# A change to a kernel

A Trainium2 kernel in Tile for eight cores. Each change is traced through the code before it is run; then its result is given, and at the end why.

## The inputs

From the reference program:

~~~python
D_MODEL = 2048
BATCH = 1
SEQ = 256
DEPTH = 2
CHUNK = 64
QB = 128
HEAD_DIM = 64
A_HEADS = 16
A_KV_HEADS = 4
WINDOW = 128
WINDOW_CHUNKS = WINDOW // CHUNK
B_HEADS = 16
KV_RANK = 256
IDX_HEADS = 8
IDX_DIM = 64
TOPK_MAX = 256
C_HEADS = 16
C_HEAD_DIM = 128
NUM_BUCKETS = 32
MAX_DISTANCE = 128
D_FF = 5632
CONV_W = 3
EPS = 1e-6
N_EVEN = (DEPTH + 1) // 2
N_ODD = DEPTH // 2
EVEN_SPLITS = (A_HEADS * HEAD_DIM, A_KV_HEADS * HEAD_DIM, A_KV_HEADS * HEAD_DIM,
               B_HEADS * HEAD_DIM, KV_RANK, IDX_HEADS * IDX_DIM, IDX_DIM, IDX_HEADS)
EVEN_IN = sum(EVEN_SPLITS)
MIX_WIDTH_EVEN = (A_HEADS + B_HEADS) * HEAD_DIM
MIX_WIDTH_ODD = C_HEADS * C_HEAD_DIM
kernel_name = 'hybrid_chunk_causal_swa_dsa_stickbreak_convffn'
_drawn_inputs = setup_float32
def setup_float32(seed: int = 0) -> dict:
    key = jax.random.key(0)
    ks = jax.random.split(key, 21)
    D = D_MODEL
    def nrm(k, shape, scale):
        return jax.random.normal(k, shape, jnp.float32) * scale
    return {
        'x': nrm(ks[0], (BATCH, SEQ, D), 1.0),
        'c': nrm(ks[1], (BATCH, D), 1.0),
        'rel_bias': nrm(ks[2], (NUM_BUCKETS, A_HEADS + B_HEADS), 0.5),
        'ada_w': nrm(ks[3], (DEPTH, D, 6 * D), D ** -0.5),
        'ada_b': nrm(ks[4], (DEPTH, 6 * D), 0.02),
        'norm_mix_g': 1.0 + nrm(ks[5], (DEPTH, D), 0.02),
        'norm_ffn_g': 1.0 + nrm(ks[6], (DEPTH, D), 0.02),
        'ev_w_in': nrm(ks[7], (N_EVEN, D, EVEN_IN), D ** -0.5),
        'ev_kv_norm_g': 1.0 + nrm(ks[8], (N_EVEN, KV_RANK), 0.02),
        'ev_w_uk': nrm(ks[9], (N_EVEN, B_HEADS, HEAD_DIM, KV_RANK), KV_RANK ** -0.5),
        'ev_w_uv': nrm(ks[10], (N_EVEN, B_HEADS, KV_RANK, HEAD_DIM), KV_RANK ** -0.5),
        'ev_sinks': nrm(ks[11], (N_EVEN, A_HEADS), 0.5),
        'ev_w_out': nrm(ks[12], (N_EVEN, MIX_WIDTH_EVEN, D), MIX_WIDTH_EVEN ** -0.5),
        'od_w_in': nrm(ks[13], (N_ODD, D, 3 * MIX_WIDTH_ODD), D ** -0.5),
        'od_w_out': nrm(ks[14], (N_ODD, MIX_WIDTH_ODD, D), MIX_WIDTH_ODD ** -0.5),
        'ffn_w_up': nrm(ks[15], (DEPTH, D, 2 * D_FF), D ** -0.5),
        'ffn_conv_w': nrm(ks[16], (DEPTH, CONV_W, 2 * D_FF), CONV_W ** -0.5),
        'ffn_conv_b': nrm(ks[17], (DEPTH, 2 * D_FF), 0.02),
        'ffn_w_down': nrm(ks[18], (DEPTH, D_FF, D), D_FF ** -0.5),
        'final_g': 1.0 + nrm(ks[19], (D,), 0.02),
    }
def setup_float32(seed=0):
    import zlib
    import numpy as np
    out = dict(_drawn_inputs(seed))
    spreads = {}
    factors = {'norm_mix_g': 3.079,
     'norm_ffn_g': 3.011,
     'ev_kv_norm_g': 8.0,
     'ev_sinks': 64.0,
     'ffn_conv_b': 3.607,
     'final_g': 8.296}
    for name, (base, spread) in spreads.items():
        noise = np.random.default_rng([zlib.crc32(name.encode()), seed]).standard_normal(out[name].shape)
        drawn = base * np.exp(spread * noise) if base else spread * noise
        out[name] = __import__('jax').numpy.asarray(drawn.astype(out[name].dtype))
    for name, factor in factors.items():
        out[name] = (out[name] * factor).astype(out[name].dtype)
    return out
def setup_inputs():
    return {k: jnp.asarray(v).astype(jnp.bfloat16) for k, v in setup_float32(0).items()}
~~~

## The kernel

This version passes the check below. Parts that the changes do not touch are left out, as marked.

~~~python
import numpy as np
import ml_dtypes
from concourse import mybir, masks
import concourse.bass as bass
BF, F32, F16 = mybir.dt.bfloat16, mybir.dt.float32, mybir.dt.float16
AF = mybir.ActivationFunctionType
OP = mybir.AluOpType
AX = mybir.AxisListType
ET = mybir.EngineType
EPS = 1e-6
OFF = (0, 128, 320, 448, 576, 256)
NEG = -1e30
_RUNS = [(15, 165),
         (14, 27), (13, 18), (12, 14), (11, 9), (10, 7), (9, 4), (8, 4), (7, 1), (6, 1), (5, 1), (4, 1), (3, 1), (2, 1), (1, 1), (0, 1), (17, 1), (18, 1), (19, 1), (20, 1), (21, 1), (22, 1), (23, 1), (24, 4), (25, 4), (26, 7), (27, 9), (28, 14), (29, 18), (30, 27), (31, 38)]
_BUCKETS = [b for b, n in _RUNS for _ in range(n)]
def input_shard_spec():
    a = ("core_a", "core_b", "hbm")
    return {
        "x": (None, None, a),
        "norm_mix_g": (None, a), "norm_ffn_g": (None, a), "final_g": (a,),
        "ev_w_uk": (None, a, None, None), "ev_w_uv": (None, a, None, None), "ev_sinks": (None, a),
        "ev_w_out": (None, None, a), "od_w_out": (None, None, a),
        "ffn_w_down": (None, a, None),
    }
def _tables():
# ... lines 26 to 37 left out
    sel = np.tile(np.eye(32), (4, 1))
# ... lines 39 to 44 left out
    spread[:16] = np.tile(np.eye(16), (1, 8))
    sel = np.ascontiguousarray(np.concatenate([sel, pick.reshape(128, 32), spread], axis=1)).astype(np.float32)
    bf = lambda a: np.ascontiguousarray(a).astype(ml_dtypes.bfloat16)
    return bf(tab), bf(onehot), np.ascontiguousarray(valid), sel
def kernel(tc, ins, outs):
    nc = tc.nc
    V, S, T, G, SP = nc.vector, nc.scalar, nc.tensor, nc.gpsimd, nc.sync
# ... lines 52 to 56 left out
    with ExitStack() as es:
        P = es.enter_context(tc.sbuf_pool(name="p", bufs=1))
        W = es.enter_context(tc.sbuf_pool(name="w", bufs=1))
        A = es.enter_context(tc.sbuf_pool(name="a", bufs=2))
        PS = es.enter_context(tc.psum_pool(name="ps", bufs=1))
        def pt(shape, dt, name):
            return P.tile(shape, dt, name=name)
        def at(shape, dt, name, bufs=2):
            size = (4 if dt == F32 else 2) * int(np.prod(shape[1:]))
            for lim, n in ((512, 8), (1024, 8), (2048, 5)):
                if size <= lim and size > lim // 8:
                    t = A.tile([128, lim // 4], F32, name=name, tag=f"t{lim}", bufs=n)[0:shape[0]]
                    if dt != F32:
                        t = t.bitcast(dt)
                    t = t[:, 0:int(np.prod(shape[1:]))]
                    if len(shape) == 3:
                        t = t.rearrange("p (a b) -> p a b", a=shape[1])
                    return t
            return A.tile(shape, dt, name=name, tag=name, bufs=bufs)
        def ps(dt=F32, tag="mm", bufs=4, n=None):
            n = n or (512 if dt == F32 else 1024)
            return PS.tile([128, n], dt, name="ps_" + tag, tag=tag, bufs=bufs)
        def pss():
            return ps(tag="st", bufs=2)
        def psa(dt=F32):
            return ps(dt=dt, tag="at", bufs=2)
        es.enter_context(tc.manual_schedule(engines={ET.PE, ET.SP}))
        S.preload_act_table_set("natural_log_exp_and_others")
        recent = []
        ahead, split = [4], [1]
        small = []
        def one(dst, src):
            d = SP.dma_start(out=dst, in_=src)
            if len(recent) >= ahead[0]:
                tc.add_manual_dep(d.ins, recent[-ahead[0]].ins.name,
                                  mybir.DependencyInfo(mybir.DependencyClass.Sync, mybir.DependencyReason.DATA),
                                  reason="limit the loads in flight")
            recent.append(d)
            if small and len(recent) > 7:
                small.pop(0)()
        def wdma(dst, src, parts=2):
            parts = parts * split[0] if parts == 2 else parts
            n = dst.shape[1] // parts
            for i in range(parts):
                one(dst[:, n * i:n * i + n], src[:, n * i:n * i + n])
        def w4(shape, name, tag="w4"):
            return W.tile(shape, BF, name=name, tag=tag, bufs={"w4": 8, "ada": 4, "dn": 5}[tag])
        def wu(i, name):
            return W.tile([128, 8, (320, 384)[i]], BF, name=name, tag=f"wu{i}", bufs=4)
        busy = pt([128, 512], BF, "busy")
        V.memset(busy[:], 1.0)
        def warm(n):
            p = ps()
            for _ in range(n):
                T.matmul(p[:], busy[:, 0:128], busy[:], start=True, stop=True)
        pid = SP.partition_id()
        xin = pt([128, 2, 256], BF, "xin")
# ... lines 114 to 121 left out
        def later(dst, src):
            def go():
                with nc.allow_non_contiguous_dma(reason="small columns"):
                    SP.dma_start(out=dst, in_=src)
            small.append(go)
        S.dma_start(out=rows[12:14], in_=ins["norm_mix_g"][:, :])
        S.dma_start(out=rows[14:16], in_=ins["norm_ffn_g"][:, :])
# ... lines 129 to 154 left out
        ada_v = ins["ada_w"].rearrange("l (k p) (j f) -> p l k j f", p=128, j=6)
        def load_ada(l, j):
            ts = []
            for i in range(2):
                t = w4([128, 8, 256], f"ada{l}{j}{i}", "ada")
                wdma(t[:], ada_v[:, l, 8 * i:8 * i + 8, j, bass.ds(pid * 256, 256)])
                ts.append(t)
            return ts
        ada_t = {}
        for j in (1, 0):
            ada_t[0, j] = load_ada(0, j)
        win = ins["ev_w_in"][0].rearrange("(k p) f -> p k f", p=128)
        w_ix = pt([128, 2, 584], BF, "w_ix")
        wdma(w_ix[:], ins["ev_w_in"][0][bass.ds(pid * 256, 256), 2816:3400].rearrange("(k p) f -> p k f", p=128), parts=1)
        ahead[0] = 2
        w_cl = [w4([128, 8, 256], f"w_cl{i}") for i in range(2)]
        for i in range(2):
# ... lines 172 to 175 left out
        w_qb = w4([128, 16, 128], "w_qb")
        ahead[0] = 3
        wdma(w_qa[:], win[:, :, bass.ds(pid * 128, 128)], parts=4)
        wdma(w_kv[:, :, 0:64], win[:, :, bass.ds(kvg * 64 + 1024, 64)])
        wdma(w_kv[:, :, 64:128], win[:, :, bass.ds(kvg * 64 + 1280, 64)])
        wdma(w_qb[:], win[:, :, bass.ds(pid * 128 + 1536, 128)], parts=4)
        ahead[0] = 4
        def load_out(name, src):
            v = src.rearrange("(k p) f -> p k f", p=128)
            ts = []
            for i in range(2):
                t = w4([128, 8, 256], f"{name}{i}")
                wdma(t[:], v[:, 8 * i:8 * i + 8])
                ts.append(t)
            return ts
        up_v = ins["ffn_w_up"].rearrange("l (k p) (g f) -> p l k g f", p=128, g=2)
        def load_up(l, ps_=(0, 1)):
            ts = {}
            for i in ps_:
                c0, cn_ = ((0, 320), (320, 384))[i]
                for g in range(2):
                    for kc in range(2):
                        n = f"up{l}{i}{g}{kc}"
                        t = wu(i, n)
                        wdma(t[:], up_v[:, l, 8 * kc:8 * kc + 8, g, bass.ds(pid * 704 + c0, cn_)], parts=4)
                        ts[i, g, kc] = t
            return ts
        def up_w(up, g, k, c0, n):
            i = 0 if c0 < 320 else 1
            c0 -= 320 * i
            return up[i, g, k // 8][:, k % 8, c0:c0 + n]
        dn5 = pt([128, 2048], BF, "dn5")
        V.memset(dn5[64:128], 0.0)
        def load_down(l):
            ts = []
            for k in range(6):
                n = 128 if k < 5 else 64
                t = w4([128, 2048], f"dn{l}{k}", "dn") if k < 5 else dn5
                wdma(t[0:n], ins["ffn_w_down"][l, OFF[k]:OFF[k] + n])
                ts.append(t)
            return ts
        ada_t[0, 2] = load_ada(0, 2)
        w_out0 = load_out("wo", ins["ev_w_out"][0])
        ada_t[0, 4] = load_ada(0, 4)
        ada_t[0, 3] = load_ada(0, 3)
        up0 = load_up(0)
        dn0 = load_down(0)
        ada_t[0, 5] = load_ada(0, 5)
        for j in (1, 0):
            ada_t[1, j] = load_ada(1, j)
        identh = pt([128, 128], F16, "identh")
        V.tensor_copy(identh[:], ident)
# ... lines 228 to 237 left out
        def stt(out_, in0, scalar, in1, op0, op1):
            V.scalar_tensor_tensor(out=out_, in0=in0, scalar=scalar, in1=in1, op0=op0, op1=op1)
        HM = pt([128, 8, 2, 256], F16, "HM")
        HL = pt([128, 8, 2, 256], BF, "HL")
        HF = pt([128, 8, 2, 256], F16, "HF")
        FR = HL[:].rearrange("p a b f -> p (a b f)").rearrange("p (h c R f) -> p h c R f", h=2, c=2, R=8)
        FIN = HM[:].rearrange("p a b f -> p (a b f)").bitcast(BF).rearrange("p (h c R f) -> p h c R f", h=2, c=2, R=8)
        SSQ = pt([8, 4, 128], F32, "SSQ")
        WIP = pt([16, 8, 2, 8], F32, "WIP")
        MK = pt([128, 2, 256], BF, "MK")
        FS = pt([128, 2, 8, 1], F32, "FS")
        OB = pt([128, 2, 8, 2, 128], F16, "OB")
        OBv = [OB[:, h] for h in range(2)]
        QIP = OB[0:64].rearrange("p a b c d -> p (a b c d)").bitcast(F32).rearrange("p (R h b q) -> p R h b q", R=8, h=8, b=2)
        KIP = HL[0:64].rearrange("p a b f -> p (a b f)").bitcast(F32).rearrange("p (R k) -> p R k", R=8)
        groups = [list(range(8))]
        shared = [HM[:], HL[:], HF[:], OB[:], SSQ[:], WIP[:], MK[:], FS[:]]
        cc = es.enter_context(tc.collective(replica_groups=groups, shared_outs=shared, sems=44))
        used = [0]
        def bcast(dst, src, **kw):
            sem = cc.sems[used[0]]
            used[0] += 1
            cc.remote_dma_broadcast_einops(dst, src, remote_sem=sem, **kw)
            cc.wait_inc(sem, 16, acquire=[dst])
# ... lines 262 to 267 left out
        def norm_sq(hb, full=False):
            n = 256 if full else 128
            sl = slice(128 * hb, 128 * hb + n)
            sq = at([128, 2, n], F32 if full else BF, "sq")
            for ft in range(2):
                V.tensor_tensor(out=sq[:, ft], in0=x[:, ft, sl], in1=x[:, ft, sl], op=OP.mult)
            return sq
        def norm_ssq(sq, slot, full=False):
            n = 256 if full else 128
            p = pss()
            for ft in range(2):
                T.matmul(p[0:1, 0:n], ones1[:] if full else onesb[:], sq[:, ft], start=(ft == 0), stop=(ft == 1))
            r = at([1, n], F32, "ssqrow")
            V.tensor_copy(r, p[0:1, 0:n])
            dst = SSQ[:, slot:slot + n // 128].rearrange("p a b -> p (a b)")
            bcast(dst, r, repeat="R p f -> S (R p) f")
            return dst
        def rstd_bc(src, n):
            p = pss()
            T.matmul(p[:, 0:n], ones8[:], src, start=True, stop=True)
            rs = at([128, n], F32, "rs")
            S.activation(rs, p[:, 0:n], AF.Ln, bias=epst[:], scale=1.0 / 2048)
            S.activation(rs, rs, AF.Exp, scale=-0.5)
            return rs
        src = norm_ssq(norm_sq(0, True), 0, True)
        cols = pt([128, 2, 18], F32, "cols")
        pst = ps(dt=BF)
# ... lines 295 to 305 left out
        pc = pss()
        T.matmul(pc[:, 0:16], cf[:], identf[0:16, 0:16], start=True, stop=True)
        cact = pt([128, 16, 2], F16, "cact")
        V.tensor_copy(cact[:, :, 0], pc[:, 0:16])
        V.tensor_tensor(out=cact[:, :, 1], in0=pc[:, 0:16], in1=cact[:, :, 0], op=OP.subtract)
        mods = pt([128, 12, 2], F32, "mods")
        gsc = pt([128, 4, 2], F32, "gsc")
        def mod(l, j):
            mod_ev(l, j, mod_mm(l, j))
        def mod_mm(l, j):
            ts = ada_t[l, j]
            pm = pss()
            n = 2 if l == 0 and j < 2 else 1
            for ft in range(2):
                for k in range(16):
                    T.matmul(pm[:, n * ft:n * ft + n], ts[k // 8][:, k % 8, ft * 128:ft * 128 + 128], cact[:, k, 0:n],
                             start=(k == 0), stop=(k == 15))
            return pm
        def mod_ev(l, j, pm):
            n = 2 if l == 0 and j < 2 else 1
            m = mods[:, l * 6 + j]
            if n == 2:
                V.tensor_reduce(out=m, in_=pm[:, 0:4].rearrange("p (a b) -> p a b", b=2), axis=AX.X, op=OP.add)
                V.tensor_tensor(out=m, in0=m, in1=cols[:, :, l * 6 + j], op=OP.add)
            else:
                V.tensor_tensor(out=m, in0=pm[:, 0:2], in1=cols[:, :, l * 6 + j], op=OP.add)
            if j in (1, 4):
                n = (12 if j == 1 else 14) + l
                stt(gsc[:, 2 * l + j // 4], m, 1.0, cols[:, :, n], OP.add, OP.mult)
        def M(l, j, ft):
            return mods[:, l * 6 + j, ft:ft + 1]
        def norm_h(src, l, which, hb, dst):
            sl = slice(128 * hb, 128 * hb + 128)
            rs = rstd_bc(src, 128)
            hf = at([128, 2, 128], F32, "hf")
            hi = at([128, 2, 128], F16, "hi")
            for ft in range(2):
                stt(hf[:, ft], x[:, ft, sl], gsc[:, 2 * l + which, ft:ft + 1], rs, OP.mult, OP.mult)
            S.activation(hi[:, 0], hf[:, 0], AF.Identity, bias=M(l, 3 * which, 0))
            V.tensor_scalar(out=hi[:, 1], in0=hf[:, 1], scalar1=M(l, 3 * which, 1), scalar2=None, op0=OP.add)
            bcast(dst[:, :, :, sl], hi, repeat="R p t f -> S p R t f")
        warm(6)
        mod(0, 1)
        warm(4)
        rs0 = rstd_bc(src, 256)
        mod(0, 0)
        warm(7)
        hf0 = at([128, 2, 256], F32, "hf0")
        hi0 = at([128, 2, 256], F16, "hi0")
# ... lines 355 to 359 left out
        bcast(HM[:], hi0, repeat="R p t f -> S p R t f")
        qipv = HF[0:64].rearrange("p a b f -> p (a b f)").bitcast(F32).rearrange("p (b h q) -> p b h q", b=2, h=8)
        qip = [qipv[:, b] for b in range(2)]
        for pr2 in range(2):
# ... lines 364 to 389 left out
        def conv_cols(l, j, g):
            if j < 5:
                return [cw[:, j, l * 6 + t * 2 + g:l * 6 + t * 2 + g + 1] for t in range(3)] + \
                       [cw[:, j, 12 + 2 * l + g:13 + 2 * l + g]]
            return [cw[:, 6, l * 3 + t:l * 3 + t + 1] for t in range(3)] + [cw[:, 6, 6 + l:7 + l]]
        KA = [pt([128, 256], F16, f"KA{h}") for h in range(2)]
        KB = [pt([128, 256], F16, f"KB{h}") for h in range(2)]
# ... lines 397 to 399 left out
        VA = pt([128, 2, 192], F16, "VA")
        VB = pt([128, 2, 192], F16, "VB")
# ... lines 402 to 407 left out
        ALL = slice(0, 256)
        st = {}
        def hk(H, k, sl):
            return H[:, k // 2, k % 2, sl]
        def l0_scores():
# ... lines 413 to 422 left out
            pw = pss()
            T.matmul(pw[:, 0:16], spread, w16[:], start=True, stop=True)
            we = at([128, 2, 16], F32, "we")
            for g in range(2):
# ... lines 427 to 430 left out
            for g in range(2):
                T.matmul(p[:, 256 * g:256 * g + 256], QIs[:, 128 * g:128 * g + 128], KIs, start=True, stop=True)
            r = at([128, 2, 256], F32, "ridx")
            for g in range(2):
# ... lines 435 to 466 left out
        def l0_norm_c():
            p = pss()
            for rt in range(2):
                T.matmul(p[:, 0:256], ones, st["csq"][:, rt], start=(rt == 0), stop=(rt == 1))
            rs = at([128, 256], F32, "crs")
            S.activation(rs, p[:, 0:256], AF.Ln, bias=epst[:], scale=1.0 / 256)
            S.activation(rs, rs, AF.Exp, scale=-0.5)
            st["crs"] = rs
        def l0_cn():
            for rt in range(2):
                stt(cn[:, rt], st["craw"][:, rt], kvgc[:, rt:rt + 1], st["crs"], OP.mult, OP.mult)
        def l0_q(w, dst):
            pq = ps()
            for k in range(16):
                T.matmul(pq[:, 0:256], w[:, k], hk(HM, k, ALL), start=(k == 0), stop=(k == 15))
            S.activation(dst[:], pq[:, 0:256], AF.Copy, scale=0.125)
        def l0_kv():
            pq = ps()
            for k in range(16):
                T.matmul(pq[:, 0:256], w_kv[:, k], hk(HM, k, ALL), start=(k == 0), stop=(k == 15))
            kv = at([128, 256], F16, "kvt")
            S.activation(kv, pq[:, 0:256], AF.Copy)
            S.activation(KA[0][0:64, :], pq[0:64, 0:256], AF.Copy)
            S.activation(KA[1][64:128, :], pq[0:64, 0:256], AF.Copy)
            st["kv"] = kv
        def l0_va():
            pv = ps(F16)
            for b in range(2):
                T.transpose(pv[:, 128 * b:128 * b + 128], st["kv"][:, 128 * b:128 * b + 128], identh[:])
            S.activation(VA[:, :, 64:128], pv[:, 0:256].rearrange("p (b f) -> p b f", b=2)[:, :, 64:128], AF.Copy)
# ... lines 497 to 510 left out
        class Attend:
            def __init__(self, hb, q, K, bt, dsa, Vp, vcols, slot):
                self.__dict__.update(hb=hb, q=q, K=K, bt=bt, dsa=dsa, Vp=Vp, vcols=vcols, slot=slot, nk=128 * (hb + 1))
            def scores(self):
                hb, nk = self.hb, self.nk
                sco = ps() if self.dsa else psa()
                self.sv = sco[:, 0:2 * nk].rearrange("p (h k) -> p h k", h=2)
                for h in range(2):
                    o = self.sv[:, h]
                    T.matmul(o, self.q[:, 128 * hb:128 * hb + 128], self.K[h][:, 0:nk], start=True, stop=False)
                    T.matmul(o, anti, BT[:, self.bt + h, 256 - nk:256], start=False, stop=not self.dsa)
                    if self.dsa:
                        T.matmul(o, ident, MK[:, hb, 0:nk], start=False, stop=True)
            def rowmax(self):
                self.nm = at([128, 2], F32, "nm")
                V.tensor_reduce(out=self.nm[:], in_=self.sv, axis=AX.X, op=OP.max, negate=True)
                if not self.dsa:
                    V.tensor_tensor(out=self.nm[:], in0=self.nm[:], in1=nsink[:], op=OP.min)
            def exp(self):
                self.pr = at([128, 2, 256], F16, "pr")
                self.den = at([128, 2], F32, "den")
                for h in range(2):
                    S.activation(self.pr[:, h, 0:self.nk], self.sv[:, h], AF.Exp, bias=self.nm[:, h:h + 1], accum_out=self.den[:, h:h + 1])
                if not self.dsa:
                    self.es = at([128, 2], F32, "es")
                    for h in range(2):
                        S.activation(self.es[:, h:h + 1], sinkf[:, h:h + 1], AF.Exp, bias=self.nm[:, h:h + 1])
            def scale(self):
                if not self.dsa:
                    V.tensor_tensor(out=self.den[:], in0=self.den[:], in1=self.es[:], op=OP.add)
                V.reciprocal(out=self.den[:], in_=self.den[:])
                for h in range(2):
                    pr = self.pr[:, h, 0:self.nk]
                    V.tensor_scalar(out=pr, in0=pr, scalar1=self.den[:, h:h + 1], scalar2=None, op0=OP.mult)
            def trans(self):
                nkt = self.hb + 1
                ptp = psa(F16)
                for h in range(2):
                    for kt in range(nkt):
                        c = (h * nkt + kt) * 128
                        T.transpose(ptp[:, c:c + 128], self.pr[:, h, 128 * kt:128 * kt + 128], identh[:])
                self.pT = at([128, 4, 128], F16, "pT")
                S.activation(self.pT[:, 0:2 * nkt].rearrange("p a b -> p (a b)"), ptp[:, 0:2 * self.nk], AF.Copy)
            def out(self):
                hb, nkt = self.hb, self.hb + 1
                po = pss()
                n = 0
                for h in range(2):
                    for kt in range(nkt):
                        T.matmul(po[:, 0:128], self.Vp[:, kt, self.vcols[h]:self.vcols[h] + 128], self.pT[:, h * nkt + kt],
                                 start=(n == 0), stop=(n == 2 * nkt - 1))
                        n += 1
                if self.slot == 0:
                    opay[hb] = at([128, 2, 128], F16, "opay")
                V.tensor_copy(opay[hb][:, self.slot], po[:, 0:128])
                if self.slot == 1:
                    bcast(OBv[hb], opay[hb], repeat="R p t f -> S p R t f")
        def mix_out(l, hb, w):
            sl = slice(128 * hb, 128 * hb + 128)
            p = ps()
            for ft in range(2):
                for k in range(16):
                    R, t = (k % 8, k // 8) if l == 0 else (k // 2, k % 2)
                    T.matmul(p[:, 128 * ft:128 * ft + 128], w[k // 8][:, k % 8, 128 * ft:128 * ft + 128], OBv[hb][:, R, t],
                             start=(k == 0), stop=(k == 15))
            for ft in range(2):
                stt(x[:, ft, sl], p[:, 128 * ft:128 * ft + 128], M(l, 2, ft), x[:, ft, sl], OP.mult, OP.add)
# ... lines 578 to 582 left out
        def pu():
            turn[0] += 1
            return psa() if turn[0] % 3 == 2 else ps()
        def ffn_up(l, hb, up, js, hook=None, flush=False):
            lo = 0 if hb == 0 else 126
            n = 128 if hb == 0 else 130
            off = n - 128
            def tap(p, acc, c, d, dst=None):
                dst = acc if dst is None else dst
                if hb == 0:
                    stt(dst[:, d:128], p[:, 0:128 - d], c, acc[:, d:128], OP.mult, OP.add)
                    if dst is not acc:
                        V.tensor_copy(dst[:, 0:d], acc[:, 0:d])
                else:
                    stt(dst, p[:, 2 - d:130 - d], c, acc, OP.mult, OP.add)
            def first(p, acc, cs):
                S.activation(acc, p[:, off:off + 128], AF.Identity, scale=cs[2], bias=cs[3])
            def clamp(g, np_):
                t = at([128, 128], F16, "gt")
                V.tensor_scalar(out=t[0:np_], in0=g, scalar1=-80.0, scalar2=None, op0=OP.max)
                return t[0:np_]
            def later_gate(dst, t, g, v):
                pend.append(lambda: V.tensor_tensor(out=v, in0=g, in1=v, op=OP.mult))
                pend.append(lambda: V.tensor_tensor(out=dst, in0=v, in1=t, op=OP.mult))
            def step():
                if pend:
                    pend.pop(0)()
            for j in js:
                p = pu()
                if j == 5:
                    for k in range(16):
                        for g in range(2):
                            T.matmul(p[64 * g:64 * g + 64, 0:n], up_w(up, g, k, OFF[5], 64), hk(HF, k, slice(lo, lo + n)),
                                     start=(k == 0), stop=(k == 15))
                else:
                    for k in range(16):
                        T.matmul(p[:, 0:n], up_w(up, 0, k, OFF[j], 128), hk(HF, k, slice(lo, lo + n)),
                                 start=(k == 0), stop=(k == 15))
                if hook:
# ... lines 622 to 644 left out
                for k in range(16):
                    T.matmul(p[:, 0:n], up_w(up, 1, k, OFF[j], 128), hk(HF, k, slice(lo, lo + n)),
                             start=(k == 0), stop=(k == 15))
                cs = conv_cols(l, j, 1)
# ... lines 649 to 651 left out
                S.activation(e, e, AF.Ln, bias=1.0)
                S.activation(t, e, AF.Exp, scale=-1.0)
                tap(p, acc1, cs[1], 1)
                tap(p, acc1, cs[0], 2, y1)
                later_gate(mid[hb][:, j], t, y, y1)
            if flush:
                step()
                step()
        pays = {}
        def ffn_down(l, hb, c, dn, qs=(0, 1)):
            if 0 in qs:
                pays[hb, c] = at([128, 8, 128], BF, "pay")
            pay = pays[hb, c]
            for q in qs:
                p = ps()
                for i, k in enumerate((0, 1, 5, 2, 3, 4)):
                    wk = dn[k][:].rearrange("p (s c f) -> p c s f", c=2, f=128)
                    T.matmul(p[:].rearrange("p (s f) -> p s f", s=4), mid[hb][:, k], wk[:, c, 4 * q:4 * q + 4],
                             start=(i == 0), stop=(i == 5))
                dst = pay[:, 4 * q:4 * q + 4].rearrange("p a b -> p (a b)")
                if q == 0:
                    S.activation(dst, p[:], AF.Copy)
                else:
                    V.tensor_copy(dst, p[:])
            if 1 in qs:
                bcast(FR[:, hb, c], pay[:], rearrange="R p S f -> S p R f")
        def ffn_sum(l, hb, c):
            sl = slice(128 * hb, 128 * hb + 128)
            p = pss()
            for R in range(8):
                T.matmul(p[:, 0:128], FR[:, hb, c, R], ident, start=(R == 0), stop=(R == 7))
            stt(x[:, c, sl], p[:, 0:128], M(l, 5, c), x[:, c, sl], OP.mult, OP.add)
        KT = pt([128, 2, 256], F16, "KT")
        VC = pt([128, 2, 256], F16, "VC")
        QT = [None, None]
        def l1_q(hb, wq, hook=None):
            sl = slice(128 * hb, 128 * hb + 128)
            QT[hb] = at([128, 2, 128], F16, "QT")
            pq = ps()
            for h in range(2):
                for k in range(16):
                    T.matmul(pq[:, 128 * h:128 * h + 128], wq[k // 8][:, k % 8, 128 * h:128 * h + 128], hk(HM, k, sl),
                             start=(k == 0), stop=(k == 15))
                if hook and h == 0:
                    hook()
            S.activation(QT[hb].rearrange("p a b -> p (a b)"), pq[:, 0:256], AF.Copy, scale=128.0 ** -0.5)
        def l1_k(hb, wk):
            sl = slice(128 * hb, 128 * hb + 128)
            pk = ps()
            for h in range(2):
                for k in range(16):
                    T.matmul(pk[:, 128 * h:128 * h + 128], wk[k // 8][:, k % 8, 128 * h:128 * h + 128], hk(HM, k, sl),
                             start=(k == 0), stop=(k == 15))
            V.tensor_copy(KT[:, :, sl], pk[:, 0:256].rearrange("p (a b) -> p a b", a=2))
        def l1_v(hb, wv, hook=None):
            sl = slice(128 * hb, 128 * hb + 128)
            pv = ps()
            for k in range(16):
                T.matmul(pv[:, 0:256], hk(HM, k, sl), wv[k // 8][:, k % 8], start=(k == 0), stop=(k == 15))
                if hook and k == 10:
                    hook()
            V.tensor_copy(VC[:, hb], pv[:, 0:256])
        def l1_s(hb):
            nkt = hb + 1
            n = 2 * nkt * 128
            pz = psa()
            for kt in range(nkt):
                for h in range(2):
                    c = (2 * kt + h) * 128
                    T.matmul(pz[:, c:c + 128], KT[:, h, 128 * kt:128 * kt + 128], QT[hb][:, h], start=True, stop=True)
            e = at([128, 512], F32, "e")
            S.activation(e[:, 0:n], pz[:, 0:n], AF.Abs)
            S.activation(e[:, 0:n], e[:, 0:n], AF.Exp, scale=-1.0)
            S.activation(e[:, 0:n], e[:, 0:n], AF.Ln, bias=1.0)
            sp = at([128, 4, 128], F16, "sp")
            stt(sp[:, 0:2 * nkt].rearrange("p a b -> p (a b)"), pz[:, 0:n], 0.0, e[:, 0:n], OP.max, OP.add)
            for h in range(2):
                V.tensor_tensor(out=sp[:, 2 * hb + h], in0=sp[:, 2 * hb + h], in1=strict, op=OP.mult)
            st["sp", hb] = sp
        def l1_o(hb):
            nkt = hb + 1
            n = 2 * nkt * 128
            sp = st["sp", hb]
            pa = psa()
            for kt in range(nkt):
                for h in range(2):
                    c = (2 * kt + h) * 128
                    o = pa[:, c:c + 128]
                    T.matmul(o, KT[:, h, 128 * kt:128 * kt + 128], QT[hb][:, h], start=True, stop=False)
                    if kt == hb:
                        T.matmul(o, ident, dmask, start=False, stop=False)
                    else:
                        T.matmul(o, nones, sp[:, 2 * hb + h], start=False, stop=False)
                    T.matmul(o, nlow, sp[:, 2 * kt + h], start=False, stop=True)
            st["pa", hb] = pa
        def l1_v_o(hb):
            nkt = hb + 1
            n = 2 * nkt * 128
            pa = st["pa", hb]
            a = at([128, 4, 128], F16, "aw")
            S.activation(a[:, 0:2 * nkt].rearrange("p a b -> p (a b)"), pa[:, 0:n], AF.Exp)
            po = pss()
            for h in range(2):
                for kt in range(nkt):
                    T.matmul(po[:, 128 * h:128 * h + 128], VC[:, kt, 128 * h:128 * h + 128], a[:, 2 * kt + h],
                             start=(kt == 0), stop=(kt == nkt - 1))
            op_ = at([128, 2, 128], F16, "opay")
            V.tensor_copy(op_[:].rearrange("p a b -> p (a b)"), po[:, 0:256])
            bcast(OBv[hb], op_[:], repeat="R p t f -> S p R t f")
        def final_ssq(hb):
            sl = slice(128 * hb, 128 * hb + 128)
            sq = at([128, 2, 128], BF, "sq")
            S.activation(sq[:], x[:, :, sl], AF.Square)
            p = pss()
            for ft in range(2):
                T.matmul(p[:, 0:1], sq[:, ft], ones[:, 0:1], start=(ft == 0), stop=(ft == 1))
            r = at([128, 1], F32, "fssq")
            V.tensor_copy(r[:], p[:, 0:1])
            bcast(FS[:, hb], r[:], repeat="R p o -> S p R o")
        def final_send(hb, c):
            sl = slice(128 * hb, 128 * hb + 128)
            xg = at([128, 128], BF, "xg")
            pf = psa(BF)
            V.tensor_scalar(out=xg, in0=x[:, c, sl], scalar1=cols[:, c, 16:17], scalar2=None, op0=OP.mult)
            T.transpose(pf[:, 0:128], xg, ident)
            xt = at([128, 128], BF, "xt")
            S.activation(xt, pf[:, 0:128], AF.Copy)
            bcast(FIN[:, hb, c], xt, repeat="R p f -> S p R f")
        def final_out(hb):
            s = at([128, 1], F32, "fs")
            V.tensor_reduce(out=s[:], in_=FS[:, hb].rearrange("p r o -> p (r o)"), axis=AX.X, op=OP.add)
            S.activation(s[:], s[:], AF.Ln, bias=epst[:], scale=1.0 / 2048)
            S.activation(s[:], s[:], AF.Exp, scale=-0.5)
            o = w4([128, 2048], f"o{hb}")
            ov = o[:].rearrange("p (R c f) -> p c R f", R=8, c=2)
            V.tensor_scalar(out=ov[:, 0], in0=FIN[:, hb, 0], scalar1=s[:], scalar2=None, op0=OP.mult)
            V.tensor_scalar(out=ov[:, 1, 0:5], in0=FIN[:, hb, 1, 0:5], scalar1=s[:], scalar2=None, op0=OP.mult)
            S.activation(ov[:, 1, 5:8], FIN[:, hb, 1, 5:8], AF.Copy, scale=s[:])
            SP.dma_start(out=out[0, 128 * hb:128 * hb + 128, :], in_=o[:])
        es.enter_context(tc.manual_schedule(engines={ET.Activation, ET.DVE}))
        A0, A1 = [Attend(hb, qa, KA, 0, False, VA, (64, 0), 0) for hb in range(2)]
        B0, B1 = [Attend(hb, qb, KB, 2, True, VB, (0, 64), 1) for hb in range(2)]
        pst = ps()
        T.matmul(pst[0:4, 0:384], rb[:], oneh[:], start=True, stop=True)
        ubf = pt([4, 384], BF, "ubf")
        S.activation(ubf[:], pst[0:4, 0:384], AF.Copy)
        u_d = tc.dram_tile([4, 384], BF, name="u_d")
        S.dma_start(out=u_d[:], in_=ubf[:])
        BT = pt([128, 4, 256], BF, "BT")
        ud = u_d[:]
        warm(10)
        l0_proj_c(0, 32)
        l0_scores()
        warm(3)
        l0_topk()
        sinkf = pt([128, 2], F32, "sinkf")
        nsink = pt([128, 2], F32, "nsink")
        S.activation(sinkf[:], sinks[:], AF.Copy)
        S.activation(nsink[:], sinks[:], AF.Copy, scale=-1.0)
        ukT = pt([128, 2, 128], BF, "ukT")
        pst = ps(dt=BF)
        for t in range(2):
            T.transpose(pst[:, t * 128:t * 128 + 128], uk[:, t * 128:t * 128 + 128], ident)
        S.activation(ukT[:].rearrange("p a b -> p (a b)"), pst[:, 0:256], AF.Copy)
        l0_norm_c()
        warm(4)
        l0_q(w_qa, qa)
        S.dma_start(out=BT[:], in_=bass.AP(ud.tensor, ud.offset, [[1, 128], [384, 4], [1, 256]]))
        l0_kv()
        l0_q(w_qb, qb)
        l0_va()
        S.activation(BT[64:128, 0:2, 192:256], BT[64:128, 0:2, 192:256], AF.Copy, bias=NEG, scale=0.0)
        S.activation(BT[0:64, 0:2, 0:64], BT[0:64, 0:2, 0:64], AF.Copy, bias=NEG, scale=0.0)
        pm = mod_mm(0, 2)
        A0.scores()
        A1.scores()
        l0_cn()
        A0.rowmax()
        l0_kvb()
        A1.rowmax()
        A0.exp()
        mod_ev(0, 2, pm)
        B0.scores()
        B1.scores()
        B0.rowmax()
        A0.scale()
        B0.exp()
        B1.rowmax()
        A0.trans()
        B0.scale()
        A1.exp()
        B0.trans()
        A0.out()
        A1.scale()
        B0.out()
        B1.exp()
        A1.trans()
        B1.scale()
        warm(2)
        A1.out()
        B1.trans()
        warm(2)
        B1.out()
        mod(0, 4)
        warm(3)
        mod(0, 3)
        for i in range(2):
            V.tensor_copy(cvr[:, 704 + 64 * i:768 + 64 * i], cvr[:, 256:320])
        cw = pt([128, 7, 16], F32, "cw")
        pst = ps(dt=BF)
        for j in range(6):
            c0 = OFF[j] if j < 5 else 704
            T.transpose(pst[:, j * 16:j * 16 + 16], cvr[:, c0:c0 + 128], ident[0:16, 0:16])
        V.tensor_copy(cw[:, 0:6].rearrange("p a b -> p (a b)"), pst[:, 0:96])
        for g in range(2):
            V.tensor_copy(cw[64 * g:64 * g + 64, 6, 0:8], cw[64 * g:64 * g + 64, 5, g:16:2])
        mix_out(0, 0, w_out0)
        warm(4)
        s0 = norm_ssq(norm_sq(0), 2)
        warm(9)
        norm_h(s0, 0, 1, 0, HF)
        odv = ins["od_w_in"][0].rearrange("(k p) (j f) -> p k j f", p=128, j=3)
        od = []
        for j in range(3):
            ts = []
            for i in range(2):
                t = w4([128, 8, 256], f"od{j}{i}")
                wdma(t[:], odv[:, 8 * i:8 * i + 8, j, bass.ds(pid * 256, 256)])
                ts.append(t)
            od.append(ts)
        ahead[0], split[0] = 5, 2
        up1 = load_up(1, (0,))
        w_out1 = load_out("wo1", ins["od_w_out"][0])
        ada_t[1, 2] = load_ada(1, 2)
        ada_t[1, 4] = load_ada(1, 4)
        up1.update(load_up(1, (1,)))
        ada_t[1, 3] = load_ada(1, 3)
        S_ = {}
        def go(name, slot):
            def f():
                S_[name] = norm_ssq(S_[name], slot)
            return f
        mix_out(0, 1, w_out0)
        S_["b"] = norm_sq(1)
        warm(3)
        go("b", 3)()
        warm(4)
        ffn_up(0, 0, up0, [0])
        ffn_up(0, 0, up0, [1], lambda: norm_h(S_["b"], 0, 1, 1, HF))
        ffn_up(0, 0, up0, [5, 2, 3, 4])
        mod(0, 5)
        ffn_up(0, 1, up0, [0, 1, 5], flush=True)
        ffn_down(0, 0, 0, dn0)
        ffn_down(0, 0, 1, dn0)
        ffn_up(0, 1, up0, [2], flush=True)
        ffn_sum(0, 0, 0)
        ffn_sum(0, 0, 1)
        S_["a"] = norm_sq(0)
        ffn_up(0, 1, up0, [3], go("a", 0))
        mod(1, 1)
        mod(1, 0)
        ffn_up(0, 1, up0, [4], flush=True)
        ffn_down(0, 1, 0, dn0, [0])
        norm_h(S_["a"], 1, 0, 0, HM)
        ffn_down(0, 1, 0, dn0, [1])
        ffn_down(0, 1, 1, dn0)
        dn1 = load_down(1)
        ada_t[1, 5] = load_ada(1, 5)
        l1_q(0, od[0])
        ffn_sum(0, 1, 0)
        l1_k(0, od[1])
        ffn_sum(0, 1, 1)
        S_["b"] = norm_sq(1)
        l1_v(0, od[2], go("b", 1))
        l1_s(0)
        mod(1, 2)
        norm_h(S_["b"], 1, 0, 1, HM)
        l1_o(0)
        l1_v_o(0)
        mod(1, 4)
        l1_k(1, od[1])
        mix_out(1, 0, w_out1)
        S_["a"] = norm_sq(0)
        l1_v(1, od[2], go("a", 2))
        l1_q(1, od[0])
        mod(1, 3)
        norm_h(S_["a"], 1, 1, 0, HF)
        l1_s(1)
        l1_o(1)
        ffn_up(1, 0, up1, [0], lambda: l1_v_o(1))
        ffn_up(1, 0, up1, [1], flush=True)
        mix_out(1, 1, w_out1)
        S_["b"] = norm_sq(1)
        ffn_up(1, 0, up1, [5])
        ffn_up(1, 0, up1, [2], go("b", 3))
        ffn_up(1, 0, up1, [3], lambda: norm_h(S_["b"], 1, 1, 1, HF))
        ffn_up(1, 0, up1, [4])
        ffn_up(1, 1, up1, [0, 1, 5], flush=True)
        ffn_down(1, 0, 0, dn1)
        ffn_down(1, 0, 1, dn1)
        ffn_up(1, 1, up1, [2], flush=True)
        mod(1, 5)
        ffn_sum(1, 0, 0)
        ffn_sum(1, 0, 1)
        ffn_up(1, 1, up1, [3], lambda: final_ssq(0))
        ffn_up(1, 1, up1, [4], flush=True)
        final_send(0, 0)
        final_send(0, 1)
        ffn_down(1, 1, 0, dn1)
        ffn_down(1, 1, 1, dn1)
        ffn_sum(1, 1, 0)
        final_send(1, 0)
        ffn_sum(1, 1, 1)
        final_ssq(1)
        final_send(1, 1)
        final_out(0)
        final_out(1)
~~~

## The check

Each version is built for the chip and then run in the instruction-level simulator with its race detector on. The run must end, and the outputs must be finite and agree with the reference within bounds. A version can fail by a data race, a semaphore race, a deadlock, NaN or inf, wrong values, a read of memory that it has not written, or a refusal by the build. The simulator fills memory that was never written with NaN and refuses most reads of bytes that still belong to an earlier tile. Tile gives a tile its slot at its first write; tiles of one tag take their slots in the order in which the code first writes them, while other ready work may be reordered; a deadlock over slots is found when the kernel is built.

## Change 1, to the kernel above

~~~diff
--- before.py
+++ after.py
@@ -849,12 +849,6 @@
         B1.scale()
         warm(2)
         A1.out()
-        B1.trans()
-        warm(2)
-        B1.out()
-        mod(0, 4)
-        warm(3)
-        mod(0, 3)
         for i in range(2):
             V.tensor_copy(cvr[:, 704 + 64 * i:768 + 64 * i], cvr[:, 256:320])
         cw = pt([128, 7, 16], F32, "cw")
@@ -865,10 +859,17 @@
         V.tensor_copy(cw[:, 0:6].rearrange("p a b -> p (a b)"), pst[:, 0:96])
         for g in range(2):
             V.tensor_copy(cw[64 * g:64 * g + 64, 6, 0:8], cw[64 * g:64 * g + 64, 5, g:16:2])
+        B1.trans()
+        warm(2)
+        B1.out()
+        warm(2)
         mix_out(0, 0, w_out0)
         warm(4)
         s0 = norm_ssq(norm_sq(0), 2)
-        warm(9)
+        mod(0, 4)
+        warm(2)
+        mod(0, 3)
+        warm(2)
         norm_h(s0, 0, 1, 0, HF)
         odv = ins["od_w_in"][0].rearrange("(k p) (j f) -> p k j f", p=128, j=3)
         od = []
@@ -879,13 +880,13 @@
                 wdma(t[:], odv[:, 8 * i:8 * i + 8, j, bass.ds(pid * 256, 256)])
                 ts.append(t)
             od.append(ts)
-        ahead[0], split[0] = 5, 2
+        ahead[0], split[0] = 4, 2
         up1 = load_up(1, (0,))
         w_out1 = load_out("wo1", ins["od_w_out"][0])
         ada_t[1, 2] = load_ada(1, 2)
         ada_t[1, 4] = load_ada(1, 4)
+        ada_t[1, 3] = load_ada(1, 3)
         up1.update(load_up(1, (1,)))
-        ada_t[1, 3] = load_ada(1, 3)
         S_ = {}
         def go(name, slot):
             def f():
@@ -899,8 +900,8 @@
         ffn_up(0, 0, up0, [0])
         ffn_up(0, 0, up0, [1], lambda: norm_h(S_["b"], 0, 1, 1, HF))
         ffn_up(0, 0, up0, [5, 2, 3, 4])
+        ffn_up(0, 1, up0, [0, 1, 5], flush=True)
         mod(0, 5)
-        ffn_up(0, 1, up0, [0, 1, 5], flush=True)
         ffn_down(0, 0, 0, dn0)
         ffn_down(0, 0, 1, dn0)
         ffn_up(0, 1, up0, [2], flush=True)
@@ -908,9 +909,9 @@
         ffn_sum(0, 0, 1)
         S_["a"] = norm_sq(0)
         ffn_up(0, 1, up0, [3], go("a", 0))
+        ffn_up(0, 1, up0, [4], flush=True)
         mod(1, 1)
         mod(1, 0)
-        ffn_up(0, 1, up0, [4], flush=True)
         ffn_down(0, 1, 0, dn0, [0])
         norm_h(S_["a"], 1, 0, 0, HM)
         ffn_down(0, 1, 0, dn0, [1])
@@ -926,9 +927,12 @@
         l1_s(0)
         mod(1, 2)
         norm_h(S_["b"], 1, 0, 1, HM)
+        warm(3)
         l1_o(0)
+        warm(2)
         l1_v_o(0)
         mod(1, 4)
+        warm(8)
         l1_k(1, od[1])
         mix_out(1, 0, w_out1)
         S_["a"] = norm_sq(0)
@@ -937,20 +941,21 @@
         mod(1, 3)
         norm_h(S_["a"], 1, 1, 0, HF)
         l1_s(1)
+        warm(10)
+        ffn_up(1, 0, up1, [0], flush=True)
         l1_o(1)
-        ffn_up(1, 0, up1, [0], lambda: l1_v_o(1))
-        ffn_up(1, 0, up1, [1], flush=True)
+        ffn_up(1, 0, up1, [1], lambda: l1_v_o(1))
+        ffn_up(1, 0, up1, [5, 2], flush=True)
         mix_out(1, 1, w_out1)
         S_["b"] = norm_sq(1)
-        ffn_up(1, 0, up1, [5])
-        ffn_up(1, 0, up1, [2], go("b", 3))
-        ffn_up(1, 0, up1, [3], lambda: norm_h(S_["b"], 1, 1, 1, HF))
-        ffn_up(1, 0, up1, [4])
-        ffn_up(1, 1, up1, [0, 1, 5], flush=True)
-        ffn_down(1, 0, 0, dn1)
+        ffn_up(1, 0, up1, [3], go("b", 3))
+        ffn_up(1, 0, up1, [4], flush=True)
+        mod(1, 5)
+        ffn_down(1, 0, 0, dn1, [0])
+        norm_h(S_["b"], 1, 1, 1, HF)
+        ffn_down(1, 0, 0, dn1, [1])
         ffn_down(1, 0, 1, dn1)
-        ffn_up(1, 1, up1, [2], flush=True)
-        mod(1, 5)
+        ffn_up(1, 1, up1, [0, 1, 5, 2], flush=True)
         ffn_sum(1, 0, 0)
         ffn_sum(1, 0, 1)
         ffn_up(1, 1, up1, [3], lambda: final_ssq(0))
~~~

### Trace

1. The hunks in order.
- Hunk 1: in the layer 0 attention tail, `B1.trans()`, `B1.out()`, `mod(0, 4)` and `mod(0, 3)` leave their place. The `cvr`/`cw` block now comes first (tile `cw`; one `pst` of PSUM tag "mm").
- Hunk 2: B1's two calls return after that block. The two `mod` calls follow `norm_ssq(norm_sq(0), 2)`, and the `warm` counts change (tags "mm", "st"; `mods`, `gsc`).
- Hunk 3: `ahead[0]` goes from 5 to 4. `load_ada(1, 3)` moves ahead of `load_up(1, (1,))` (tags "ada", "wu1"; SP order).
- Hunk 4: `mod(0, 5)` goes behind `ffn_up(0, 1, up0, [0, 1, 5])`.
- Hunk 5: `mod(1, 1)` and `mod(1, 0)` go behind `ffn_up(0, 1, up0, [4])`.
- Hunk 6: `warm` calls are added around `l1_o(0)`, `l1_v_o(0)` and `mod(1, 4)`.
- Hunk 7: layer 1 FFN. `l1_o(1)` and `l1_v_o(1)` go one block later, `mix_out(1, 1)` goes later, `mod(1, 5)` and `ffn_down(1, 0, ...)` come earlier, and flushes are regrouped (tags "at", "t512", "t1024", "t2048"; `pend`, `mid`, SSQ slot 3, HF, FR).
Partly unseen: `ffn_up`'s middle lines and `l0_topk`. The loads of `cvr` are also unseen.

2. Weight slots of tag "ada": 4 buffers, two per load, so two pairs. Load order is now (0,1) (0,0) (0,2) (0,4) (0,3) (0,5) (1,1) (1,0) (1,2) (1,4) (1,3) (1,5). Each load waits for the `mod` two places earlier: (0,5) for mod(0,4), (1,1) for mod(0,3), (1,0) for mod(0,5), (1,2) for mod(1,1), (1,4) for mod(1,0), (1,3) for mod(1,2), (1,5) for mod(1,4). The sequence of `mod` calls on PE is 1,0,2,4,3,5 for layer 0 and 1,0,2,4,3,5 for layer 1, which is the load order.

3. SP and PE are both kept in program order, so does SP stall on a slot that PE frees only after needing a later load?
- SP at ada(0,5) waits for mod(0,4). PE before that needs `w_out0`, ada(0,4) and earlier loads, all ahead on SP.
- SP at ada(1,0) waits for mod(0,5). PE before it runs `ffn_up(0, 1, up0, [0, 1, 5])`, which reads `up0`, loaded earlier. The `od` tiles behind the stall are first read by `l1_q(0, od[0])`, after mod(0,5).
- SP at `load_up(1, (0,))` waits for the "wu0" tiles. j = 0, 1, 5 have OFF 0, 128, 256, all below 320, so they are done after `ffn_up(0, 1, up0, [0, 1, 5])`.
- SP at ada(1,3) waits for mod(1,2), which runs after `l1_s(0)`. PE up to there needs `od` and ada(1,2), both ahead. Behind the stall sit `up1` part 1, `dn1` and ada(1,5). Their first readers are j = 2 of `ffn_up(1, 0, up1, [5, 2])`, `ffn_down(1, 0, 0, dn1, [0])` and `mod(1, 5)`, all later than mod(1,2).
No cycle forms. `ahead` 4 only makes a load wait for a nearer earlier one: `recent[-ahead[0]]` is always already issued.

4. The `cvr` block now precedes mod(0,4) on PE. Could its input be stuck behind ada(0,5), which waits for mod(0,4)? Small loads are popped in `one()` once `len(recent) > 7`, one per load. Up to ada(0,5), the printed pieces are about 8+1+4+4+4+4 for the first projections, 16 for ada(0,2), `w_out0`, ada(0,4), ada(0,3), then 32 for `up0` and 12 for `dn0`: about 85, hence over 70 pops. The number of small loads is not printed, but more than 70 small columns is implausible. No printed `one()` lies between the block's old and new places, so every load it had is already recorded.

5. PSUM "mm" (4 slots) around that block: B0 scores, B1 scores, a `warm` tile, then `pst`. B0's tile dies at `B0.exp()`, B1's at `B1.exp()`, both earlier in the code. `pst` dies at the copy into `cw[:, 0:6]`. The later `warm(2)` finds free slots. B1's probabilities are written by `B1.scale()` before the moved `B1.trans()`.

6. Are the modulations ready where read? `mix_out(0, 0, w_out0)` reads `M(0, 2)`, written by `mod_ev(0, 2, pm)` earlier. `norm_h(s0, 0, 1, 0, HF)` reads `gsc[:, 1]` from mod(0,4) and `M(0, 3)`; both calls stand before it. `ffn_sum(0, 0, c)` reads `M(0, 5)`, after the moved call. `norm_h(S_["a"], 1, 0, 0, HM)` follows mod(1,1) and mod(1,0). `ffn_sum(1, 0, 0)` follows `mod(1, 5)`. All hold.

7. PSUM "st" (2 slots): each `mod` evacuates `pm` at once, and `norm_ssq` copies its row out before mod(0,4). Live count is at most one at each new tile.

8. PSUM "at" (2 slots) with `pa` live: `l1_o(1)` takes one slot until the hook in `ffn_up(1, 0, up1, [1], lambda: l1_v_o(1))`. `pu()` gives `psa` only when `turn[0] % 3 == 2`, so at most one of the two tiles of j = 1 is there, and the previous block's tile has had its printed taps emitted. `pa` plus one fits. `l1_v_o` itself takes only `pss()`.

9. SBUF ring "t512" (8 slots): `QT[1]` (512 bytes) now stays live across `ffn_up(1, 0, up1, [0], flush=True)`. Does that exceed eight? Before j = 0, `pend` has been drained by the flush after `[4]` of layer 0, so the block brings only its own tiles, some unseen. The old order kept the 512-byte `sq` of `S_["b"]` live across all of j = 5 and into j = 2. Tile takes any free slot of a tag, so one held tile does not block the rest unless seven more live at once. The printed names suggest about six or seven, fewer at any moment. `sp` sits in "t1024", also 8 slots, with little traffic. The unseen tile count keeps this a residual risk, not a finding.

10. Are `mid` writes emitted before `ffn_down` reads them? Each block appends two closures in `later_gate`, and a flush pops two. For the six blocks plus three of layer 0 the old code needs twelve pops before `ffn_down(0, 0, ...)`, so ordinary blocks must step about twice. In layer 1: [0] flush leaves 0; [1] leaves 2; 5 and 2 leave 2, flush 0; [3] leaves 2; [4] leaves 2, flush 0. If j = 5 did not step at all, the count after [5, 2] and its flush would be 2, [3] and [4] keep it at 2, and the last flush gives 0. For hb = 1, `[0, 1, 5, 2]` flush, `[3]`, `[4]` flush gives 0 in both cases too. `mid[0]` is complete before the earlier `ffn_down(1, 0, 0, dn1, [0])`.

11. Shared buffers across cores: a remote write must follow the readers on every core.
- FR[:, 0, c] is rewritten by `ffn_down(1, 0, c)`. Its last read is `ffn_sum(0, 0, c)`, whose result feeds the SSQ slot 0 broadcast that every core consumed long before.
- SSQ slot 3 was read in layer 0's `norm_h(S_["b"], 0, 1, 1, HF)`, whose HF broadcast each core then waited for.
- HF columns 128 to 255 are rewritten by `norm_h(S_["b"], 1, 1, 1, HF)`. Layer 0's readers ended in `ffn_up(0, 1, up0, [4])`, and each core's later FR payload depends on them. Layer 1's hb = 0 blocks read 0 to 127 only.
- FIN over HM follows `mix_out(1, 1)`, which consumed OB payloads built from the last HM reads.
The number of `bcast` calls is unchanged, each takes its own `cc.sems` entry, so no semaphore is reused.

12. `ffn_down(1, 0, 0, dn1, [0])` makes `pays[0, 0]` anew, and `[1]` after `norm_h` fills the second half before the broadcast of c = 0. "t2048" has five slots, and `norm_h` takes none of them.

13. Added `warm` calls write a fresh "mm" bank from `busy`, with `start=True`, and nothing reads it. At each place no more than one other "mm" tile is live. PE alone touches them.

14. Weighing: no step gives a fault. The riskiest change is `ada_t[1, 3]` ahead of `load_up(1, (1,))` together with the later `mod` calls. It closes because `mod(1, 2)` precedes every reader of `up1` part 1, `dn1` and ada(1,5). Residual doubt is the slot count of "t512" in step 9 and the unseen small loads. The version is expected to pass.

Verdict before the run: it passes the check (chance of passing: 86 in 100).

### Result

The version passed the check.

## Why change 1 passed

A near version read memory that it had not written, or went out of bounds:

~~~text
concourse.bass_interp.WorkerFailure: Worker process crashed during simulation: 2 (exit code 1), 5 (exit code 1), 6 (exit code 1), 7 (exit code 1), 8 (exit code 1)
Worker 2 raised RuntimeError: Attempt to read data for sbuf tensor mods_340 (id: 78) accessed memory that's uninitialized
(The other workers' errors are in this exception's `raised`, and on stderr.)
~~~

From that version to this one:

~~~diff
--- before.py
+++ after.py
@@ -886,6 +886,6 @@
         ada_t[1, 2] = load_ada(1, 2)
         ada_t[1, 4] = load_ada(1, 4)
+        ada_t[1, 3] = load_ada(1, 3)
         up1.update(load_up(1, (1,)))
-        ada_t[1, 3] = load_ada(1, 3)
         S_ = {}
         def go(name, slot):
@@ -939,7 +939,7 @@
         l1_v(1, od[2], go("a", 2))
         l1_q(1, od[0])
+        mod(1, 3)
         norm_h(S_["a"], 1, 1, 0, HF)
         l1_s(1)
-        mod(1, 3)
         warm(10)
         ffn_up(1, 0, up1, [0], flush=True)
~~~

The place that the near version breaks is the pairing of `norm_h(S_["a"], 1, 1, 0, HF)` with `mod(1, 3)`. `norm_h` with `which` 1 reads `M(l, 3 * which, 0)` and `M(l, 3 * which, 1)`, that is `mods[:, 9]`. Its only writer is `mod_ev(1, 3, pm)`, through `m = mods[:, l * 6 + j]`. In this version `mod(1, 3)` stands directly before that `norm_h`, so the write is traced before the read and Tile can order the two.

The near version had `mod(1, 3)` after `l1_s(1)`, behind the reader. Nothing writes `mods[:, 9]` before that, and the simulator stopped with uninitialized memory in `mods_340`. The message names the tensor and not the reader; the load move writes nothing in `mods`, and moving `mod(1, 3)` removed the fault, so the reader is one of the two uses of `M(1, 3, ft)` in this `norm_h`, the `bias` of the activation or the `scalar1` of the `tensor_scalar`. The rule comes from the message and from the code order: Tile of itself makes a read wait for a write only if the code has already issued that write.

The load move goes with it. With `ada_t[1, 3]` loaded ahead of `load_up(1, (1,))`, its "ada" slots still wait on `mod(1, 2)`, and the weights `mod(1, 3)` needs no longer stand behind `up1` part 1. No run shows the load move alone.

On a chip. No chip run of this version is shown, and a pass in the simulator leaves that open.

The trace in hindsight. The forecast was right. The trace did not close the read that decided the near version: step 6 lists five calls that read the modulations and ends "All hold", yet leaves out `norm_h(S_["a"], 1, 1, 0, HF)` reading `M(1, 3, ft)`, and step 14 names the slot order as the riskiest change instead.

Step 13 holds: at each added `warm` the code has already evacuated the "mm" tiles before it, so its bound of one other live tile is kept.

Steps 4, 9 and 10 rested on left-out lines; the pass settles the small loads, the "t512" slots and `mid`.

To carry over. When a change moves calls that fill slices of one persistent tile, list every reader of each slice, the ones inside helpers with computed indices included, and check that the writer is issued before it.
